# A change to a kernel

A Trainium2 kernel in raw Bass. Each change is traced through the code before it is run; then its result is given, and at the end why.

## The inputs

From the reference program:

~~~python
D_MODEL = 1024
BATCH = 1
SEQ = 128
DEPTH = 2
DEC_BATCH = 1
DEC_SEQ = 256
PAST_LEN = 128
GRID_W = 64
N_MIXERS = 2
N_RWKV_LAYERS = (DEPTH + 1) // 2
N_NA_LAYERS = DEPTH // 2
HEAD_DIM = 64
N_HEADS = D_MODEL // HEAD_DIM
DECAY_LORA = 64
ICLR_LORA = 64
GATE_LORA = 128
WIN_ROWS = 8
WIN_COLS = 16
N_GROUPS = 4
EXPERTS_PER_GROUP = 4
N_EXPERTS = N_GROUPS * EXPERTS_PER_GROUP
TOP_K_IN_GROUP = 2
D_EXPERT = 256
N_MOD = 6
NORM_EPS = 1e-6
GN_EPS = 64e-5
ATTN_BLOCK = 128
kernel_name = 'bidir_rwkv7_natten_hmoe_step'
~~~

The reference program's inputs, by name, type and shape:

~~~text
x_prompt: float32 [1, 128, 1024]
x_sample: float32 [1, 256, 1024]
c: float32 [1, 1024]
state_rwkv: float32 [1, 1, 2, 16, 64, 64]
cache_na_k: float32 [1, 1, 128, 16, 64]
cache_na_v: float32 [1, 1, 128, 16, 64]
c_ctx: float32 [1024]
norm_mix: float32 [2, 1024]
norm_ffn: float32 [2, 1024]
ada_w: float32 [2, 1024, 6144]
ada_b: float32 [2, 6144]
rwkv_mu: float32 [1, 6, 1024]
rwkv_w_r: float32 [1, 1024, 1024]
rwkv_w_k: float32 [1, 1024, 1024]
rwkv_w_v: float32 [1, 1024, 1024]
rwkv_w_o: float32 [1, 1024, 1024]
rwkv_w0: float32 [1, 2, 1024]
rwkv_w1: float32 [1, 2, 1024, 64]
rwkv_w2: float32 [1, 2, 64, 1024]
rwkv_a0: float32 [1, 2, 1024]
rwkv_a1: float32 [1, 2, 1024, 64]
rwkv_a2: float32 [1, 2, 64, 1024]
rwkv_g1: float32 [1, 1024, 128]
rwkv_g2: float32 [1, 128, 1024]
rwkv_k_k: float32 [1, 1024]
rwkv_k_a: float32 [1, 1024]
rwkv_r_k: float32 [1, 16, 64]
rwkv_lnx_g: float32 [1, 1024]
rwkv_lnx_b: float32 [1, 1024]
na_w_qkv: float32 [1, 1024, 3072]
na_w_o: float32 [1, 1024, 1024]
na_rpb: float32 [1, 16, 15, 31]
moe_w_grp: float32 [2, 1024, 4]
moe_b_grp: float32 [2, 4]
moe_w_exp: float32 [2, 1024, 16]
moe_b_exp: float32 [2, 16]
moe_w1: float32 [2, 16, 1024, 256]
moe_w3: float32 [2, 16, 1024, 256]
moe_w2: float32 [2, 16, 256, 1024]
final_norm: float32 [1024]
~~~

## The kernel

This version passes the check below. Parts that the changes do not touch are left out, as marked.

~~~python
from contextlib import ExitStack
import numpy as np
import concourse.bass as bass
from concourse import mybir
F32 = mybir.dt.float32
BF16 = mybir.dt.bfloat16
I32 = mybir.dt.int32
ALU = mybir.AluOpType
ACT = mybir.ActivationFunctionType
AX = mybir.AxisListType
P = 128
D = 1024
DC = D // P
CTX, LAT = 128, 256
T = CTX + LAT
NT = T // P
H, HD = 16, 64
NS = 6
PIECE = 2048
NE, DE = 16, 256
BT = 64
OVER = 2 * T // (BT + 1)
BLOCKS = NE + OVER
PAIRS = (BLOCKS + 1) // 2
THRESHOLDS = T // BT - 1
NOWHERE = 1 << 20
PAIR = [(0, 1), (2, 3)] + [(4 + j, NE + j) for j in range(OVER)] + [(NE - 1,)]
# ... lines 28 to 35 left out
V_NMIX, V_NFFN, V_FIN, V_C, V_CCTX, V_MU, V_KK, V_KA, V_RK = 0, 16, 32, 40, 48, 56, 104, 112, 120
# ... lines 37 to 39 left out
S_Y, S_PF, S_PB, S_AF, S_AB, S_R, S_K, S_V, S_NKK = range(9)
# ... lines 41 to 58 left out
    earlier = s[:, None] < s[None, :]
# ... lines 60 to 90 left out
class Kernel:
    def __init__(self, nc, a, ctx):
# ... lines 93 to 100 left out
        self.ws = sb("ws", [P, 2 * 4864])
        self.ident = sb("ident", [P, P])
# ... lines 103 to 122 left out
        self.psum = ctx.enter_context(nc.psum_tensor("psum", [P, 8, 512], F32))
        self.side = [self.slab[:, i, D:D + PIECE] for i in (S_PB, S_AF, S_K, S_V, S_NKK, S_PF)]
        self.side_in = nc.alloc_semaphore(name="side_in")
        self.ring_in = [nc.alloc_semaphore(name=f"ring_in{i}") for i in range(NS)]
# ... lines 127 to 130 left out
    def sem(self, name):
        self.phase_sems.append(self.nc.alloc_semaphore(name=name))
        return self.phase_sems[-1]
    def block(self):
        def run(body):
            with self.nc.Block() as block:
                body(block)
            self.nc.clear_and_free_semaphores(self.phase_sems)
            self.nc.all_engine_barrier()
            self.phase_sems = []
        return run
    def act3(self, s):
        return self.slab[:, s, 0:DC * T].rearrange("p (c t) -> p c t", c=DC)
    def tok3(self, s):
        return self.slab[:, s, 0:NT * D].rearrange("p (n d) -> p n d", n=NT)
# ... lines 146 to 189 left out
def load_piece(k, eng, n, first=0):
    if n >= len(k.plan) or k.plan[n] is None:
        return
    slot, before = n % NS, n - NS
    while before >= first and k.plan[before] is None and before not in k.used:
        before -= NS
    if before >= first and before in k.used:
        sem, value = k.used[before]
        eng.wait_ge(sem, value)
    for dst, src in k.plan[n](slot):
        eng.dma_start(dst, src).then_inc(k.ring_in[slot], 16)
def load_side(k, eng, layer, pieces):
    for i in pieces:
        name, e = (("moe_w1", "moe_w3", "moe_w2")[i // 2], PAIR[SIDE][i % 2])
        eng.dma_start(k.side[i], k.a[name][layer][e].rearrange("(p c) n -> p (c n)", p=P)).then_inc(k.side_in, 16)
def take_piece(k, eng, n):
    eng.wait_ge(k.ring_in[n % NS], k.arrival[n])
    return k.ring[:, n % NS, :]
def prefetch(k, eng, first, last):
    for n in range(first + NS, last + NS):
        load_piece(k, eng, n, first)
# ... lines 211 to 215 left out
def phase_inputs(k):
# ... lines 217 to 229 left out
    def _(block):
        @block.sync
        def _(sp):
            sp.dma_start(k.ident[:], a["c_ident"]).then_inc(consts_in, 16)
            for n, at, m in rvecs[0:5]:
                sp.dma_start(rows[0][at:at + m, :], flat(a[n])).then_inc(vec_in, 16)
            for n in range(pieces):
                load_piece(k, sp, n)
# ... lines 238 to 258 left out
        def _(pool):
            nc.gpsimd.memset(k.silu_c[:, :, 2:32], 0.0).then_inc(sig_c, 1)
            nc.gpsimd.memset(k.eps[:], EPS).then_inc(sig_c, 1)
            pool.wait_ge(masks_in, 96)
            nc.gpsimd.tensor_copy(k.causal[:].rearrange("p d k t -> p (d k t)"), masks[:, 0:4 * P]).then_inc(sig_c, 1)
            nc.gpsimd.tensor_copy(k.level[:].rearrange("p d l t -> p (d l t)"), masks[:, 4 * P:]).then_inc(sig_c, 1)
# ... lines 265 to 282 left out
        def _(dve):
            dve.wait_ge(vec_t, 1)
            nc.vector.tensor_copy(k.vec[:], vp).then_inc(vec_ok, 1)
            dve.wait_ge(vec_ok, 1)
            nc.vector.tensor_scalar(k.omka[:], k.vec[:, V_KA:V_KA + 8], -1.0, 1.0, ALU.mult, ALU.add).then_inc(x_half, 1)
            dve.wait_ge(x_t, 8)
            nc.vector.tensor_copy(x3[:, 0:4, :], k.psum[:, 0:4, 0:T]).then_inc(x_half, 1)
# ... lines 290 to 295 left out
class Norm:
    ACT_PART, POOL_PART, DVE_PART = (0, 2, 4, 6), (1, 3, 5), (7,)
    SQ = 5000
    def __init__(self, k, name, x_slab, h_slab, tmp_slab, v_gain, mod_at, banks):
        self.k, self.mod_at = k, mod_at
        names = ("squared", "added", "summed", "rooted", "inverted", "spread", "scaled", "gained", "moved")
        (self.squared, self.added, self.summed, self.rooted, self.inverted, self.spread, self.scaled, self.gained, self.moved) = (
            k.sem(f"{name}_{n}") for n in names)
# ... lines 304 to 307 left out
        self.total, self.sq = k.ws[:, at:at + T], [k.ws[:, at + T * (i + 1):at + T * (i + 2)] for i in range(2)]
# ... lines 309 to 312 left out
    def square(self, act, c):
# ... lines 314 to 316 left out
        self.k.nc.scalar.activation(dst, self.x[:, c, :], ACT.Square).then_inc(self.squared, 1)
    def add(self, dve, c):
        dve.wait_ge(self.squared, c + 1)
        if c > 1:
            dve.wait_ge(self.added, c - 1)
        self.k.nc.vector.tensor_tensor(self.total, self.total, self.sq[c % 2], ALU.add).then_inc(self.added, 1)
    def mean_of_total(self, pe, sums=DC - 1):
# ... lines 324 to 327 left out
        last.then_inc(self.summed, 1)
    def mean_of(self, c, squares):
        for n in range(NT):
            last = self.k.nc.tensor.matmul(self.ms[:, n:n + 1], squares[:, P * n:P * n + P], self.k.mean[:, 0:1],
                                           start=c == 0 and n == 0, stop=c == DC - 1 and n == NT - 1)
        last.then_inc(self.summed, 1)
    def warm_root(self):
        self.k.nc.scalar.activation(self.warm, self.k.eps[:], ACT.Sqrt).then_inc(self.moved, 1)
    def take_root(self, act, sums):
        act.wait_ge(self.summed, sums)
        self.k.nc.scalar.activation(self.root, self.ms, ACT.Sqrt, bias=self.k.eps[:]).then_inc(self.rooted, 1)
    def invert(self, dve):
        dve.wait_ge(self.rooted, 1)
        self.k.nc.vector.reciprocal(self.inverse, self.root).then_inc(self.inverted, 1)
    def broadcast(self, pe):
        pe.wait_ge(self.inverted, 1)
        for n in range(NT):
            last = self.k.nc.tensor.matmul(self.rstd[:, P * n:P * n + P], self.inverse[:, n:n + 1].to_broadcast([P, P]), self.k.ident[:],
                                           start=True, stop=True)
        last.then_inc(self.spread, 1)
    def scale(self, dve):
        dve.wait_ge(self.spread, 1)
        for c in range(DC):
            self.k.nc.vector.tensor_tensor(self.tmp[:, c, :], self.x[:, c, :], self.rstd, ALU.mult).then_inc(self.scaled, 1)
    def gains(self):
        at = self.mod_at + DC
        self.k.nc.vector.scalar_tensor_tensor(self.gs, self.k.mod[:, at:at + DC, :], 1.0,
                                              self.gain.unsqueeze(2).to_broadcast([P, DC, 2]), ALU.add, ALU.mult).then_inc(self.gained, 1)
    def shift_act(self, act, part):
        act.wait_ge(self.gained, 1)
        for c in part:
            act.wait_ge(self.scaled, c + 1)
            for s, (t0, t1) in enumerate(((0, CTX), (CTX, T))):
                self.k.nc.scalar.activation(self.h[:, c, t0:t1], self.tmp[:, c, t0:t1], ACT.Identity,
                                            bias=self.k.mod[:, self.mod_at + c, s:s + 1], scale=self.gs[:, c, s:s + 1]).then_inc(self.moved, 1)
    def shift_on(self, eng, ops, part):
        eng.wait_ge(self.gained, 1)
        for c in part:
            eng.wait_ge(self.scaled, c + 1)
            for s, (t0, t1) in enumerate(((0, CTX), (CTX, T))):
                ops.tensor_scalar(self.h[:, c, t0:t1], self.tmp[:, c, t0:t1], self.gs[:, c, s:s + 1],
                                  self.k.mod[:, self.mod_at + c, s:s + 1], ALU.mult, ALU.add).then_inc(self.moved, 1)
    def scale_final(self, dve):
        dve.wait_ge(self.spread, 1)
# ... lines 372 to 374 left out
def phase_ada(k):
    nc = k.nc
    first = k.taken
# ... lines 378 to 381 left out
    norm = Norm(k, "mix0", S_Y, S_PF, S_NKK, V_NMIX, 0, (2, 3))
    squares = k.act3(S_AF)
    @k.block()
    def _(block):
# ... lines 386 to 403 left out
        def _(sp):
            prefetch(k, sp, first, first + DC - 2)
        @block.scalar
        def _(act):
            norm.warm_root()
            for g in range(4):
                nc.scalar.activation(squares[:, 2 * g:2 * g + 2, :], norm.x[:, 2 * g:2 * g + 2, :], ACT.Square).then_inc(norm.squared, 1)
            norm.take_root(act, 1)
            act.wait_ge(multiplied, DC)
            nc.scalar.copy(rows, k.psum[:, 0, :]).then_inc(copied, 1)
            norm.shift_act(act, (0, 1, 2))
        @block.gpsimd
        def _(pool):
            norm.shift_on(pool, nc.gpsimd, (3, 4))
        @block.vector
        def _(dve):
            for i, m in enumerate((4, 2)):
                dve.wait_ge(norm.squared, 4) if i == 0 else dve.wait_ge(norm.added, 1)
                nc.vector.tensor_tensor(squares[:, 0:m, :], squares[:, 0:m, :], squares[:, m:2 * m, :], ALU.add).then_inc(norm.added, 1)
            dve.wait_ge(norm.added, 2)
            nc.vector.tensor_tensor(norm.total, squares[:, 0, :], squares[:, 1, :], ALU.add).then_inc(norm.added, 1)
# ... lines 425 to 428 left out
            nc.vector.tensor_tensor(k.mod[:, 0:16, :].rearrange("p (g t) s -> p g t s", g=4), acc,
                                    bias.unsqueeze(3).to_broadcast([P, 4, 4, 2]), ALU.add).then_inc(added, 1)
# ... lines 431 to 433 left out
def phase_rwkv_project(k):
    nc = k.nc
    first = k.taken
# ... lines 437 to 444 left out
    zeros, zero_ok, zero_out = k.slab[:, S_NKK, 0:512], k.sem("zero_ok"), k.sem("zero_out")
# ... lines 446 to 449 left out
    def _(block):
        @block.vector
        def _(dve):
# ... lines 453 to 458 left out
            for g in range(2):
                nc.vector.scalar_tensor_tensor(dx[:, 4 * g:4 * g + 4, :], dx[:, 4 * g:4 * g + 4, :], 0.5,
                                               h[:, 4 * g:4 * g + 4, :], ALU.mult, ALU.subtract).then_inc(step, 1)
# ... lines 462 to 508 left out
        def _(sp):
            for n in range(first + NS - 2, first + NS):
                load_piece(k, sp, n, n)
            prefetch(k, sp, first, first + 14)
        @block.gpsimd
        def _(pool):
            nc.gpsimd.memset(zeros, 0.0).then_inc(zero_ok, 1)
# ... lines 516 to 521 stand in the diff
                                  zeros.rearrange("p (u t) -> p u t", u=4)).then_inc(zero_out, 16)
            act.wait_ge(proj, 1)
            nc.scalar.activation(t1, bank(0)[:, 0:T], ACT.Tanh).then_inc(read_out, 1)
            act.wait_ge(proj, 2)
# ... lines 526 to 532 left out
                    nc.scalar.copy(dst[:, c, :], bank(o)[:, 0:T]).then_inc(read_out, 1)
                    o += 1
            for j in range(4):
                for n in range(NT):
# ... lines 537 to 543 stand in the diff
    k.taken += 1
    names = ("z_done", "z_read", "consts2_in", "scanned", "kk_scaled", "kk_squared", "kk_summed", "kk_copied", "kk_rooted",
             "kk_floored", "kk_inverse", "cast_done", "nkk_ok", "state_in", "state_turned", "state_ok", "edges_ok", "mid_ok",
# ... lines 547 to 552 left out
    norm2, norm, inverse = (k.ws[0:H, 2200 + T * i:2200 + T * i + T] for i in range(3))
    mid = [k.ws[:, 3356 + 24 * d:3356 + 24 * d + 24] for d in range(2)]
    state = k.ws[0:HD, 3410:3410 + 2 * D]
    k3, kk, sq = k.act3(S_K), k.act3(S_NKK), k.act3(S_AF)
    rates = k.p4(S_Y)
# ... lines 558 to 560 left out
    def _(block):
        @block.tensor
        def _(pe):
# ... lines 564 to 577 left out
            for c in range(DC):
                pe.wait_ge(kk_squared, c + 1)
                last = nc.tensor.matmul(k.psum[0:H, 6, 0:T], k.headsum[:, c, :], sq[:, c, :], start=c == 0, stop=c == DC - 1)
# ... lines 581 to 596 left out
        def _(sp):
            sp.dma_start(reset, k.a["c_reset"]).then_inc(consts2, 16)
            sp.dma_start(k.ws[0:H, 1160:1160 + D], k.a["c_headcast"]).then_inc(consts2, 16)
            sp.dma_start(state.rearrange("i (e h j) -> i e h j", e=2, h=H),
                         k.a["state_rwkv"][0, 0].rearrange("e h i j -> i e h j")).then_inc(state_in, 16)
            for i in range(4):
                load_ada(k, sp, i)
            prefetch(k, sp, first, first + 1)
        @block.scalar
        def _(act):
# ... lines 607 to 614 left out
            for c in range(DC):
                act.wait_ge(kk_scaled, c + 1)
                nc.scalar.activation(sq[:, c, :], kk[:, c, :], ACT.Square).then_inc(kk_squared, 1)
# ... lines 618 to 632 left out
        def _(dve):
# ... lines 634 to 643 left out
            for d in range(2):
# ... lines 645 to 648 left out
                nc.vector.tensor_tensor(p, p, mid[d].unsqueeze(2).to_broadcast([P, DC * NT, P + 1]), ALU.subtract).then_inc(centred, 1)
# ... lines 650 to 657 left out
            for d, (e, n) in enumerate(((k.ep0, 1), (k.epe, 2))):
                nc.vector.tensor_tensor(k.s0t[:, d, :, :], k.psum[:, d, :].rearrange("p (c i) -> p c i", c=DC),
                                        e[:, d, :, n:n + 1].to_broadcast([P, DC, HD]), ALU.mult).then_inc(state_ok, 1)
# ... lines 661 to 663 left out
ADA = [(0, j) for j in range(4, 12)] + [(1, j) for j in range(12)]
ADA_SLOTS = (5, 0, 1, 2)
def load_ada(k, eng, i):
    n, half = divmod(i, 2)
    layer, j = ADA[n]
    src = k.a["ada_w"][layer].rearrange("(c p) n -> p c n", p=P)[:, 4 * half:4 * half + 4, 512 * j:512 * j + 512]
    eng.dma_start(k.ring[:, ADA_SLOTS[i % 4], :].rearrange("p (c n) -> p c n", c=4), src).then_inc(k.ada_in[i % 4], 16)
def phase_scan(k):
# ... lines 672 to 690 left out
    ROUNDS = [(step, q) for step in range(3) for q in range(4)]
    LAST = ROUNDS[-1]
# ... lines 693 to 745 left out
    def _(block):
# ... lines 747 to 932 left out
        def _(act):
# ... lines 934 to 959 left out
            def mod_copy(r):
                for n, o in blocks(r):
                    layer, j = ADA[n]
# ... lines 963 to 1004 left out
        def _(dve):
# ... lines 1006 to 1048 left out
            for step, q in ROUNDS:
# ... lines 1050 to 1058 left out
                for i, l in enumerate(LEVELS):
                    for d, b in enumerate(D2):
# ... lines 1061 to 1063 left out
                        nc.vector.tensor_tensor(b.t1.rearrange("p u (b m) -> p u b m", m=1 << l), src,
                                                mask.unsqueeze(1).to_broadcast([P, 4, 64 >> l, 1 << l]), ALU.mult).then_inc(t_ok[d], 1)
# ... lines 1066 to 1110 left out
        def _(pool):
# ... lines 1112 to 1116 left out
            def solve(r):
                pool.wait_ge(small_in, 32 * r + 32)
                pool.wait_ge(rest_ok[0], 2 * r + 2)
                for j in range(1, 15):
# ... lines 1121 to 1124 left out
                    nc.gpsimd.tensor_tensor(scratch[:, 0:n, 0:j], small[:, j + 1:16, j:j + 1].to_broadcast([64, n, j]),
                                            small[:, j:j + 1, 0:j].to_broadcast([64, n, j]), ALU.mult).then_inc(solved, 1)
# ... lines 1127 to 1146 left out
            for step, q in ROUNDS:
                odd = q % 2
                r = 4 * step + q
                for d, b in enumerate(D2):
                    n = TILE[step][d]
                    pool.wait_ge(y_ok[d], 2 * r + 2)
                    nc.gpsimd.tensor_copy(b.v.rearrange("p c e n -> p (c e n)"),
                                          k.tok3(S_V)[:, n, bass.ds(256 * q, 256)]).then_inc(staged[d], 1)
# ... lines 1155 to 1229 left out
def phase_rwkv_out(k):
    nc = k.nc
    first = k.taken
# ... lines 1233 to 1243 left out
    y, sq, tb = k.act3(S_Y), k.act3(S_PF), k.act3(S_PB)
    norm, router_in = Norm(k, "ffn0", S_AB, S_Y, S_PF, V_NFFN, 24, (3, 4)), k.sem("ffn0_router_in")
    af, ab, r3, k3, v3, xt, x = (k.act3(S_AF), k.act3(S_AB), k.act3(S_R), k.act3(S_K), k.tok3(S_V), k.tok3(S_NKK), k.act3(S_AB))
    @k.block()
    def _(block):
# ... lines 1249 to 1323 left out
        def _(pool):
            for g in range(4):
                nc.gpsimd.tensor_tensor(tb[:, 2 * g:2 * g + 2, :], af[:, 2 * g:2 * g + 2, :], ab[:, 2 * g:2 * g + 2, :], ALU.add).then_inc(rates_sum, 1)
            norm.shift_on(pool, nc.gpsimd, Norm.POOL_PART)
        @block.scalar
        def _(act):
            for c in range(DC):
                act.wait_ge(less_mean, c + 1)
                nc.scalar.activation(sq[:, c, :], y[:, c, :], ACT.Square).then_inc(y_squared, 1)
# ... lines 1333 to 1351 left out
        def _(dve):
# ... lines 1353 to 1394 left out
            norm.shift_on(dve, nc.vector, Norm.DVE_PART)
def load_router(k, layer, eng, sem):
# ... lines 1397 to 1399 left out
    for n, lo, hi in (("grp", 0, 4), ("exp", 4, 20)):
        eng.dma_start(w[:, :, lo:hi], a["moe_w_" + n][layer].rearrange("(c p) n -> p c n", p=P)).then_inc(sem, 16)
        eng.dma_start(bias[:, lo:hi], a["moe_b_" + n][layer].partition_broadcast(P)).then_inc(sem, 16)
    eng.dma_start(k.ws[:, 180:192], a["c_order"]).then_inc(sem, 16)
    eng.dma_start(k.ws[:, 1024:1024 + P + 2 * NT + THRESHOLDS + 2 * PAIRS], a["c_count"]).then_inc(sem, 16)
def phase_router(k, layer, h_slab):
# ... lines 1406 to 1408 left out
    (padded, part_done, part_ok, logit_done, logit_ok, step, group, exps, rows_turned, rows_read, rows_out,
     chosen, ranked, rank_ok, placed, listed, top_ok) = (k.sem(f"router{layer}_{n}") for n in names)
    h, rows = k.act3(h_slab), k.tok3(S_R)
# ... lines 1412 to 1418 left out
    listed_as = k.ws[:, 1024 + P + 2 * NT + THRESHOLDS:1024 + P + 2 * NT + THRESHOLDS + 2 * PAIRS]
    at = [192]
    def buf(*shape):
        n = int(np.prod(shape))
        v = k.ws[:, at[0]:at[0] + n]
        at[0] += n
        names = "abcd"[:len(shape)]
        return v if len(shape) == 1 else v.rearrange(f"p ({' '.join(names)}) -> p {' '.join(names)}",
                                                     **dict(zip(names, shape)))
    G5 = NG + 1
    lg, gexp, gsum = buf(NT, 20), buf(NT, 4), buf(NT)
    m1, m2, top = (buf(NT * G5) for _ in range(3))
    d1, d2, d3, mark, one1, one2, both4 = (buf(NT * G5, EPG) for _ in range(7))
    m2_g, m2_of, e2, den = buf(NT, NG), buf(NT), buf(NT), buf(NT)
    at[0] = 1200
# ... lines 1434 to 1444 stand in the diff
    five = lg.rearrange("p n (g j) -> p (n g) j", g=G5)
    rel, one_g = (v.rearrange("p (n g) j -> p n g j", n=NT)[:, :, 0, :] for v in (d1, one1))
    in_group = [v.rearrange("p (n g) j -> p n g j", n=NT)[:, :, 1:G5, :] for v in (one1, one2)]
    def wide(v, n=4):
        return v.unsqueeze(2).to_broadcast([P, v.shape[1], n])
    @k.block()
    def _(block):
        @block.sync
        def _(sp):
            load_side(k, sp, layer, range(5, 6))
            for n in range(NT):
                sp.wait_ge(rows_read, 2 * n + 2)
                sp.dma_start(a["h_rows"][P * n:P * n + P, :], rows[:, n, :]).then_inc(rows_out, 16)
            sp.wait_ge(rows_out, 16 * NT)
        @block.tensor
        def _(pe):
            def turn_rows(i):
# ... lines 1462 to 1464 left out
                for c in range(4):
                    last = nc.tensor.transpose(k.psum[:, 3 + i % 4, P * c:P * c + P], h[:, 4 * g + c, P * n:P * n + P], k.ident[:])
# ... lines 1467 to 1481 left out
            for n in range(NT):
                for m in range(n + 1):
                    nc.tensor.matmul(k.psum[:, 7, NE * n:NE * n + NE], k.causal[:, 0, 0, :] if m == n else ones,
# ... lines 1485 to 1495 left out
        def _(act):
            for i in range(2 * NT):
                act.wait_ge(rows_turned, i + 1)
                nc.scalar.copy(rows[:, i // 2, :].rearrange("t (c p) -> t p c", c=DC)[:, 64 * (i % 2):64 * (i % 2) + 64, :],
                               k.psum[:, 3 + i % 4, :].rearrange("t (p c) -> t p c", c=DC)).then_inc(rows_read, 1)
            act.wait_ge(group, 1)
            nc.scalar.activation(gexp, rel, ACT.Exp).then_inc(exps, 1)
            act.wait_ge(top_ok, 1)
            nc.scalar.activation(e2, m2_of, ACT.Exp).then_inc(exps, 1)
        @block.gpsimd
        def _(pool):
            nc.gpsimd.memset(w[:, :, 20:32], 0.0).then_inc(padded, 1)
            nc.gpsimd.memset(ones, 1.0).then_inc(chosen, 1)
            nc.gpsimd.memset(minus, -1.0).then_inc(padded, 1)
            nc.gpsimd.memset(over[:, 0:1], 0.0).then_inc(padded, 1)
        @block.vector
        def _(dve):
# ... lines 1513 to 1524 left out
            nc.vector.tensor_tensor(lg, k.psum[:, 1, 0:NT * 20].rearrange("p (n j) -> p n j", n=NT),
                                    bias.unsqueeze(1).to_broadcast([P, NT, 20]), ALU.add).then_inc(logit_ok, 1)
            dve.wait_ge(logit_ok, 1)
            then(nc.vector.tensor_reduce(m1, five, AX.X, ALU.max))
            nc.vector.tensor_tensor(d1, five, wide(m1), ALU.subtract).then_inc(group, 1)
# ... lines 1530 to 1542 left out
            total, rank = k.psum[:, 7, 3 * NE:4 * NE], k.psum[:, 7, 0:NT * NE].rearrange("p (n e) -> p n e", n=NT)
            dve.wait_ge(padded, 3)
            then(nc.vector.tensor_tensor(beyond, total.unsqueeze(2).to_broadcast([P, NE, THRESHOLDS]),
                                         bound.unsqueeze(1).to_broadcast([P, NE, THRESHOLDS]), ALU.is_gt))
            then(nc.vector.tensor_reduce(over[:, 1:1 + NE], beyond, AX.X, ALU.add))
            then(nc.vector.tensor_tensor_scan(off, over[:, 0:NE], minus, float(NE), ALU.add, ALU.add))
            then(nc.vector.tensor_copy(whole, rank))
            then(nc.vector.tensor_scalar(whole, whole, BT.bit_length() - 1, None, ALU.logical_shift_right))
            then(nc.vector.scalar_tensor_tensor(pos, whole, -float(BT), rank, ALU.mult, ALU.add))
            then(nc.vector.scalar_tensor_tensor(blk, whole, 1.0, off.unsqueeze(1).to_broadcast([P, NT, NE]), ALU.mult, ALU.add))
            then(nc.vector.scalar_tensor_tensor(blk, rank, float(BT), blk, ALU.is_ge, ALU.mult))
            then(nc.vector.tensor_tensor(blk, blk, count[:, 0:NE].unsqueeze(1).to_broadcast([P, NT, NE]), ALU.add))
            for i, src in enumerate((pos, blk)):
                then(nc.vector.tensor_tensor(prod[:, i], pick.rearrange("p k n e -> p k (n e)"),
                                             src.rearrange("p n e -> p (n e)").unsqueeze(1).to_broadcast([P, 2, NT * NE]), ALU.mult))
            nc.vector.tensor_reduce(where.rearrange("p s m -> p (s m)"), prod.rearrange("p s k (n e) -> p (s k n) e", e=NE),
                                    AX.X, ALU.add).then_inc(rank_ok, 1)
            dve.wait_ge(rank_ok, 1)
            then(nc.vector.tensor_tensor(in_blk, listed_as.unsqueeze(1).to_broadcast([P, 2 * NT, 2 * PAIRS]),
                                         where[:, 1].unsqueeze(2).to_broadcast([P, 2 * NT, 2 * PAIRS]), ALU.is_equal))
            nc.vector.tensor_tensor(in_blk, in_blk, row_id.unsqueeze(2).to_broadcast([P, 2 * NT, 2 * PAIRS]), ALU.mult).then_inc(placed, 1)
            nc.vector.tensor_tensor(in_pos, count[:, 0:BT].unsqueeze(1).to_broadcast([P, 2 * NT, BT]),
                                    where[:, 0].unsqueeze(2).to_broadcast([P, 2 * NT, BT]), ALU.is_equal).then_inc(placed, 1)
            then(nc.vector.tensor_tensor(m2_g, m2.rearrange("p (n g) -> p n g", n=NT)[:, :, 1:G5], one_g, ALU.mult))
            nc.vector.tensor_reduce(m2_of, m2_g, AX.X, ALU.add).then_inc(top_ok, 1)
            then(nc.vector.scalar_tensor_tensor(over_at, off, 1.0 - NE, count[:, 0:NE], ALU.add, ALU.add))
            then(nc.vector.tensor_tensor(flags, count[:, 0:OVER].unsqueeze(2).to_broadcast([P, OVER, NE]),
                                         over_at.unsqueeze(1).to_broadcast([P, OVER, NE]), ALU.is_ge))
            then(nc.vector.tensor_reduce(found, flags, AX.X, ALU.add))
            then(nc.vector.tensor_reduce(total_over, over[:, 1:1 + NE], AX.X, ALU.add))
            dve.wait_ge(listed, 1)
            rows_at = k.psum[:, 2, 0:PAIRS]
            then(nc.vector.tensor_scalar(missing, rows_at, 0.5, float(NOWHERE), ALU.is_lt, ALU.mult))
            then(nc.vector.tensor_scalar(second, rows_at, T + 0.5, -float(T), ALU.is_ge, ALU.mult))
# ... lines 1577 to 1579 left out
            then(nc.vector.tensor_scalar(unused, count[:, 0:OVER], total_over, float(NOWHERE), ALU.is_ge, ALU.mult))
            then(nc.vector.scalar_tensor_tensor(found, found, float(P), unused, ALU.mult, ALU.add))
            then(nc.vector.tensor_scalar(k.overflow_rows, found, row_id[:, 0:1], NE * P * layer - P - 1.0, ALU.add, ALU.add))
            dve.wait_ge(exps, 2)
            then(nc.vector.tensor_reduce(gsum, gexp, AX.X, ALU.add))
            then(nc.vector.scalar_tensor_tensor(den, e2, 1.0, gsum, ALU.add, ALU.mult))
# ... lines 1586 to 1593 stand in the diff
    k.taken += len(ringed)
    names = ("gathered0", "gathered1", "y_out0", "y_out1", "turned", "turn_read", "h_done", "silu_ok", "hid_ok", "flipped", "flip_ok",
             "y_done", "y_half0", "y_half1")
# ... lines 1597 to 1602 stand in the diff
    ys = [k.slab[:, i, 2 * D:3 * D] for i in (S_Y, S_R)]
    silu, hid, turned_hid = ([k.ws[:, at + 256 * i:at + 256 * i + 256] for i in range(2)] for at in (2048, 3072, 4096))
    def groups(s):
        return range(len(PAIR[s]))
    def parts(s):
        return BT * len(PAIR[s])
    def h_bank(s, kind):
        return 7 if kind else 2 + s % 2
    def side_at(s, kind, g):
        return 2 * kind + g if s == SIDE else 3 * (s % 2) + kind
    side_used = {}
    def taken(pe, s, kind, g):
        if (s, kind, g) in ringed:
            return take_piece(k, pe, first + ringed.index((s, kind, g)))
        i = side_at(s, kind, g)
        if s == SIDE:
            pe.wait_ge(k.side_in, 16 * NS * (layer + 1))
# ... lines 1620 to 1622 left out
    def spent(s, kind, g, event):
        if (s, kind, g) in ringed:
            k.used[first + ringed.index((s, kind, g))] = event
        else:
            side_used[s, side_at(s, kind, g)] = event
    @k.block()
    def _(block):
        @block.tensor
        def _(pe):
            def turn(s):
# ... lines 1633 to 1636 left out
                for c in range(DC):
                    last = nc.tensor.transpose(k.psum[:, c // 4, P * (c % 4):P * (c % 4) + n],
                                               rows[s % 2][0:n, P * c:P * c + P], k.ident[0:n, 0:n])
                last.then_inc(turned, 1)
# ... lines 1641 to 1648 stand in the diff
                            last = nc.tensor.matmul(k.psum[BT * g:BT * g + BT, h_bank(s, kind), 0:DE],
                                                    cols_[s % 2][:, c, BT * g:BT * g + BT], w[g][:, c, :],
                                                    start=c == 0, stop=c == DC - 1)
                    last.then_inc(h_done, 1)
                    for g in groups(s):
                        spent(s, kind, g, (h_done, 2 * s + kind + 1))
            def flip(s):
                n = parts(s)
                pe.wait_ge(hid_ok, s + 1)
                if s:
                    pe.wait_ge(flip_ok, s)
                for f in range(2):
                    at = 256 * (s % 2) + P * f
                    last = nc.tensor.transpose(k.psum[:, 4, at:at + n], hid[s % 2][0:n, P * f:P * f + P], k.ident[0:n, 0:n])
                last.then_inc(flipped, 1)
            def outer(s):
                w = [taken(pe, s, 2, g).rearrange("p (f n) -> p f n", f=2) for g in groups(s)]
                pe.wait_ge(flip_ok, s + 1)
                if s:
                    pe.wait_ge(y_half0, s)
                    pe.wait_ge(y_half1, s)
                for half in range(2):
                    for f in range(2):
                        for g in groups(s):
                            last = nc.tensor.matmul(k.psum[BT * g:BT * g + BT, 5 + half, :],
                                                    turned_hid[s % 2][:, P * f + BT * g:P * f + BT * g + BT],
                                                    w[g][:, f, 512 * half:512 * half + 512], start=f == 0, stop=f == 1)
# ... lines 1676 to 1681 stand in the diff
                if s + 1 < PAIRS:
# ... lines 1683 to 1691 stand in the diff
                n = parts(s)
                if s >= 2:
                    pool.wait_ge(turned, s - 1)
# ... lines 1695 to 1697 left out
            def put(s):
                n = parts(s)
                pool.wait_ge(y_half0, s + 1)
                pool.wait_ge(y_half1, s + 1)
                nc.gpsimd.indirect_dma_start(a["y_rows"], bass.IndirectOffsetOnAxis(ap=k.block_rows[0:n, s:s + 1], axis=0),
                                             ys[s % 2][0:n, :], None, bounds_check=2 * T - 1, oob_is_err=False).then_inc(y_out[s % 2], 16)
            def overflow(s):
                for kind in range(3):
                    i = side_at(s, kind, 1)
                    pool.wait_ge(*side_used[max(s - 2, SIDE), i])
                    table = a[("moe_w1", "moe_w3", "moe_w2")[kind]].rearrange("l e (p c) n -> (l e p) (c n)", p=P)
                    j = PAIR[s][1] - NE
                    nc.gpsimd.indirect_dma_start(k.side[i], None, table,
                                                 bass.IndirectOffsetOnAxis(ap=k.overflow_rows[:, j:j + 1], axis=0),
                                                 bounds_check=2 * NE * P - 1, oob_is_err=False).then_inc(over_in[i], 16)
            gather(0)
            gather(1)
            for s in range(PAIRS):
                if s:
                    put(s - 1)
                if s + 2 < PAIRS:
# ... lines 1719 to 1727 stand in the diff
                n = parts(s)
                act.wait_ge(turned, s + 1)
                if s >= 2:
# ... lines 1731 to 1735 left out
            for s in range(PAIRS):
                n = parts(s)
                act.wait_ge(h_done, 2 * s + 1)
                if s >= 2:
                    act.wait_ge(hid_ok, s - 1)
                nc.scalar.activation(silu[s % 2][0:n], k.psum[0:n, h_bank(s, 0), 0:DE], ACT.Silu).then_inc(silu_ok, 1)
                if s + 1 < PAIRS:
                    turn_out(s + 1)
                act.wait_ge(y_done, 2 * s + 1)
# ... lines 1745 to 1752 stand in the diff
                dve.wait_ge(h_done, 2 * s + 2)
                if s >= 2:
                    dve.wait_ge(flipped, s - 1)
                nc.vector.tensor_tensor(hid[s % 2][0:n].rearrange("s (f q) -> s q f", f=2), silu[s % 2][0:n].rearrange("s (q f) -> s q f", f=2),
                                        k.psum[0:n, h_bank(s, 1), 0:DE].rearrange("s (q f) -> s q f", f=2), ALU.mult).then_inc(hid_ok, 1)
# ... lines 1758 to 1760 left out
                nc.vector.tensor_copy(turned_hid[s % 2].rearrange("q (f s) -> q f s", f=2)[:, :, 0:n],
                                      k.psum[:, 4, 256 * (s % 2):256 * (s % 2) + 256].rearrange("q (f s) -> q f s", f=2)[:, :, 0:n]).then_inc(flip_ok, 1)
                dve.wait_ge(y_done, 2 * s + 2)
# ... lines 1764 to 1830 stand in the diff
    first = k.taken
    k.taken += 12
    proj, read_out, kt_done, kt_ok, stored = (k.sem("qkv_" + n) for n in ("done", "read", "kt_done", "kt_ok", "stored"))
# ... lines 1834 to 1837 left out
    h, q3, k3, v3 = k.act3(S_Y), k.act3(S_PF), k.act3(S_PB), k.tok3(S_V)
# ... lines 1839 to 1842 left out
    slabs = k.slab[:, S_R:S_K + 1, :].rearrange("p s n -> p (s n)")
# ... lines 1844 to 1849 left out
    def _(block):
# ... lines 1851 to 1877 left out
        def _(sp):
            sp.dma_start(k_tok, a["cache_na_k"][0, 0].rearrange("t h d -> t (h d)")).then_inc(ctx_in, 16)
            sp.dma_start(v_tok, a["cache_na_v"][0, 0].rearrange("t h d -> t (h d)")).then_inc(ctx_in, 16)
            prefetch(k, sp, first, first + 12)
            sp.wait_ge(kt_ok, 1)
            sp.dma_start(a["new_k"][0, 0].rearrange("t h d -> t (h d)"), new_k).then_inc(stored, 16)
            sp.wait_ge(read_out, 28)
            sp.dma_start(a["new_v"][0, 0].rearrange("t h d -> t (h d)"), v3[:, 0, :]).then_inc(stored, 16)
            sp.wait_ge(stored, 32)
# ... lines 1887 to 1911 left out
        def _(dve):
            nc.vector.memset(k.ws[0:H, 1024:1024 + 15 * P], 0.0).then_inc(padded, 1)
            dve.wait_ge(kt_done, 1)
            nc.vector.tensor_copy(new_k.rearrange("p (b n) -> p b n", b=2), k.psum[:, 6:8, :]).then_inc(kt_ok, 1)
            dve.wait_ge(bias_in, 192)
            dve.wait_ge(cap_in, 16)
            for g in range(4):
                part = bias[:, 4 * g:4 * g + 4].rearrange("p h e n -> p (h e) n")
                nc.vector.tensor_tensor(part, part, cap.unsqueeze(1).to_broadcast([P, 24, GRID]), ALU.min).then_inc(capped, 1)
            dve.wait_ge(kc_done, 1)
            nc.vector.tensor_copy(kc.rearrange("p c t -> p (c t)").rearrange("p (b n) -> p b n", b=2), k.psum[:, 6:8, :]).then_inc(kc_ok, 1)
def phase_attention(k):
# ... lines 1924 to 1954 left out
    def _(block):
# ... lines 1956 to 2059 left out
        def _(dve):
# ... lines 2061 to 2087 left out
            def put(c):
                dve.wait_ge(o_done, c + 1)
                o = k.psum[:, 6 + c % 2, :]
                nc.vector.tensor_copy(ot[:, c, CTX:T].rearrange("p (r n) -> p r n", n=GRID),
                                      o[:, 0:LAT].rearrange("p (r n) -> p r n", n=GRID)[:, :, ::-1]).then_inc(o_ok, 1)
                nc.vector.tensor_copy(ot[:, c, 0:CTX], o[:, LAT:LK]).then_inc(o_ok, 1)
# ... lines 2094 to 2105 left out
def phase_na_out(k):
    nc = k.nc
    first = k.taken
# ... lines 2109 to 2111 left out
    norm, router_in = Norm(k, "ffn1", S_AB, S_Y, S_PF, V_NFFN + 8, 72, (0, 1)), k.sem("ffn1_router_in")
# ... lines 2113 to 2129 left out
        def _(sp):
            load_router(k, 1, sp, router_in)
            load_side(k, sp, 1, range(5))
            for n in (first + 10, first + 11):
                load_piece(k, sp, n, n)
            for n in range(first + 6, first + 10):
                load_piece(k, sp, n, first)
            sp.wait_ge(router_in, 112)
        @block.scalar
        def _(act):
            norm.warm_root()
            for m in range(DC):
                act.wait_ge(added, 2 * m + 2)
                norm.square(act, m)
            norm.take_root(act, 1)
            norm.shift_act(act, Norm.ACT_PART)
        @block.gpsimd
        def _(pool):
            norm.shift_on(pool, nc.gpsimd, Norm.POOL_PART)
# ... lines 2149 to 2160 left out
def phase_store(k, y_slab, out_slab):
    nc = k.nc
    turned, read_out, stored = (k.sem("store_" + n) for n in ("turned", "read", "stored"))
    y, out = k.act3(y_slab), k.tok3(out_slab)
    @k.block()
    def _(block):
        @block.tensor
        def _(pe):
            for n in range(NT):
                for g in range(2):
                    for c in range(4):
                        last = nc.tensor.transpose(k.psum[:, 2 * n + g, P * c:P * c + P], y[:, 4 * g + c, P * n:P * n + P], k.ident[:])
                    last.then_inc(turned, 1)
        @block.vector
        def _(dve):
            for n in range(NT):
                for g in range(2):
                    dve.wait_ge(turned, 2 * n + g + 1)
                    nc.vector.tensor_copy(out[:, n, 512 * g:512 * g + 512], k.psum[:, 2 * n + g, :]).then_inc(read_out, 1)
        @block.sync
        def _(sp):
            for n in range(NT):
                sp.wait_ge(read_out, 2 * n + 2)
                dst = k.a["y_prompt"][0] if n == 0 else k.a["y_sample"][0, P * (n - 1):P * n, :]
                sp.dma_start(dst, out[:, n, :]).then_inc(stored, 16)
            sp.wait_ge(stored, 48)
# ... lines 2187 to 2193 left out
def program(nc, a, ctx):
    k = Kernel(nc, a, ctx)
    add_pieces(k)
    steps = [
        lambda: phase_inputs(k),
        lambda: phase_ada(k),
        lambda: phase_rwkv_project(k),
        lambda: phase_rwkv_rates(k),
# ... lines 2202 to 2215 stand in the diff
        s()
    return k
def kernel(**inputs):
# ... lines 2219 to 2223 left out
    for n, x in {**given, **constants()}.items():
        arrays[n] = x
        a[n] = nc.dram_tensor(n, x.shape, F32, kind="ExternalInput").ap()
    for n, shape in OUTPUTS:
        a[n] = nc.dram_tensor(n, shape, F32, kind="ExternalOutput").ap()
    a["h_rows"] = nc.dram_tensor("h_rows", (T, D), F32, kind="Internal").ap()
    a["y_rows"] = nc.dram_tensor("y_rows", (2 * T, D), F32, kind="Internal").ap()
    a["scratch"] = nc.dram_tensor("scratch", (H, 15, P), F32, kind="Internal").ap()
    a["bands"] = nc.dram_tensor("bands", (2, 4 * 8320), F32, kind="Internal").ap()
    a["inverses"] = nc.dram_tensor("inverses", (2, 2, 4 * 16512), F32, kind="Internal").ap()
    with ExitStack() as ctx:
        program(nc, a, ctx)
    got = run_bass_kernel_spmd(nc, [arrays], core_ids=[0]).results[0]
    return tuple(got[n] for n, _ in OUTPUTS)
~~~

## The check

Each version is built for the chip and then run in the instruction-level simulator with its race detector on. The run must end, and the outputs must be finite and agree with the reference within bounds. A version can fail by a data race, a semaphore race, a deadlock, NaN or inf, wrong values, a read of memory that it has not written, or a refusal by the build. The simulator fills memory that was never written with NaN and refuses most reads of bytes that still belong to an earlier tile.

## Change 1, to the kernel above

~~~diff
--- before.py
+++ after.py
@@ -516,6 +516,8 @@
         @block.scalar
         def _(act):
             act.wait_ge(zero_ok, 1)
+            act.dma_start(k.a["y_rows"].rearrange("(p a) (b n) -> p (a b) n", p=P, n=512),
+                          zeros.unsqueeze(1).to_broadcast([P, 4 * T // P, 512])).then_inc(zero_out, 16)
             for d in range(2):
                 for i in range(2):
                     act.dma_start(k.a["inverses"][d, i].rearrange("(u n) -> u n", u=4)[:, 0:P * P].rearrange("u (s t) -> s u t", t=P),
@@ -537,7 +539,7 @@
                     act.wait_ge(proj, o + 1)
                     nc.scalar.copy(v3[:, n, 256 * j:256 * j + 256], bank(o)[:, 0:256]).then_inc(read_out, 1)
                     o += 1
-            act.wait_ge(zero_out, 64)
+            act.wait_ge(zero_out, 80)
 def phase_rwkv_rates(k):
     nc = k.nc
     first = k.taken
@@ -1434,11 +1436,11 @@
     pick = buf(2, NT, NE)
     left, blk, pos = (buf(NT, NE) for _ in range(3))
     whole = left.bitcast(I32)
-    prod, where = buf(2, 2, NT * NE), buf(2, 2 * NT)
+    prod, where = buf(2, 2, NT * NE), k.ws[:, WHERE_AT:WHERE_AT + 4 * NT].rearrange("p (s m) -> p s m", s=2)
     over, over_at, off, flags = buf(1 + NE), buf(NE), buf(NE), buf(OVER, NE)
     found, unused, total_over = buf(OVER), buf(OVER), buf(1)
     missing, row_f, second = buf(PAIRS), buf(PAIRS), buf(PAIRS)
-    in_pos, in_blk = buf(2 * NT, BT), buf(2 * NT, 2 * PAIRS)
+    in_pos, in_blk = k.ws[:, POS_AT:POS_AT + 2 * NT * BT].rearrange("p (m r) -> p m r", m=2 * NT), buf(2 * NT, 2 * PAIRS)
     beyond, minus = buf(NE, THRESHOLDS), buf(NE)
     both, ones = k.ones16[:, P:P + NT * NE], k.ones16[:, 0:P]
     weight = k.ws[:, WEIGHT_AT:WEIGHT_AT + 2 * NT].rearrange("p (k n) -> p k n", k=2)
@@ -1586,8 +1588,9 @@
             then(nc.vector.reciprocal(weight[:, 0], den))
             then(nc.vector.tensor_tensor(weight[:, 1], weight[:, 0], e2, ALU.mult))
 ROUTER_W = 6400
+WHERE_AT, POS_AT, LAST_AT = 7200, 7220, 7620
 WEIGHT_AT = 1192
-def phase_moe(k, layer):
+def phase_moe(k, layer, x_slab, name, v_gain, mod_at):
     nc, a = k.nc, k.a
     first = k.taken
     ringed = [(s, kind, g) for s, pair in enumerate(PAIR) if s != SIDE for kind in range(3) for g, b in enumerate(pair) if b < NE]
@@ -1597,6 +1600,20 @@
     gathered0, gathered1, y_out0, y_out1, turned, turn_read, h_done, silu_ok, hid_ok, flipped, flip_ok, y_done, y_half0, y_half1 = (
         k.sem(f"moe{layer}_{n}") for n in names)
     over_in = [k.sem(f"moe{layer}_over_in{i}") for i in range(NS)]
+    fetched = [k.sem(f"moe{layer}_fetched{n}") for n in range(NT)]
+    names = ("late_ok", "weight_ok", "spread", "spread_ok", "spread_turned", "last_ok", "weighed", "summed", "y_turned", "x_added")
+    late_ok, weight_ok, spread, spread_ok, spread_turned, last_ok, weighed, summed, y_turned, x_added = (
+        k.sem(f"moe{layer}_{n}") for n in names)
+    got = [k.tok3(S_K), k.tok3(S_V)]
+    x = k.act3(x_slab)
+    norm = Norm(k, name, x_slab, S_Y, S_PF, v_gain, mod_at, (0, 1))
+    weight = k.ws[:, WEIGHT_AT:WEIGHT_AT + 2 * NT]
+    in_pos = k.ws[:, POS_AT:POS_AT + 2 * NT * BT].rearrange("p (m r) -> p m r", m=2 * NT)
+    block_of = k.ws[:, WHERE_AT + 2 * NT:WHERE_AT + 4 * NT]
+    at_last = k.ws[:, LAST_AT:LAST_AT + 2 * NT]
+    by_token = k.ws[:, LAST_AT + 16:LAST_AT + 16 + NT * BT].rearrange("p (n r) -> p n r", n=NT)
+    by_row = k.ws[0:BT, LAST_AT + 240:LAST_AT + 240 + T]
+    LAST = PAIRS - 1
     gathered, y_out = (gathered0, gathered1), (y_out0, y_out1)
     rows = [k.slab[:, S_R, D * i:D * i + D] for i in range(2)]
     cols_ = [k.slab[:, S_Y, D * i:D * i + D].rearrange("p (c s) -> p c s", c=DC) for i in range(2)]
@@ -1641,8 +1658,8 @@
             def inner(s):
                 pe.wait_ge(turn_read, 2 * s + 2)
                 for kind in range(2):
-                    if kind and s:
-                        pe.wait_ge(hid_ok, s)
+                    if kind:
+                        pe.wait_ge(*((hid_ok, s) if s else (last_ok, 1)))
                     w = [piece_cols(taken(pe, s, kind, g)) for g in groups(s)]
                     for c in range(DC):
                         for g in groups(s):
@@ -1676,6 +1693,12 @@
                     last.then_inc(y_done, 1)
                 for g in groups(s):
                     spent(s, 2, g, (y_done, 2 * s + 2))
+            def last_rows():
+                pe.wait_ge(spread_ok, NT)
+                for n in range(NT):
+                    last = nc.tensor.transpose(k.psum[0:BT, 7, P * n:P * n + P], by_token[:, n, :], k.ident[:])
+                last.then_inc(spread_turned, 1)
+            last_rows()
             turn(0)
             for s in range(PAIRS):
                 inner(s)
@@ -1683,9 +1706,32 @@
                     turn(s + 1)
                 flip(s)
                 outer(s)
+            for c in range(DC):
+                if c in (0, 4):
+                    pe.wait_ge((y_half0, y_half1)[c // 4], PAIRS)
+                nc.tensor.matmul(k.psum[:, c, 0:T], ys[LAST % 2][0:BT, P * c:P * c + P], by_row, start=True, stop=False)
+            for n in range(NT):
+                pe.wait_ge(summed, n + 1)
+                for c in range(DC):
+                    last = nc.tensor.matmul(k.psum[:, c, P * n:P * n + P], got[1][:, n, P * c:P * c + P], k.ident[:],
+                                            start=False, stop=n == NT - 1)
+                    if n == NT - 1:
+                        last.then_inc(y_turned, 1)
+            pe.wait_ge(x_added, 4)
+            for c in range(DC):
+                pe.wait_ge(norm.squared, c + 1)
+                norm.mean_of(c, norm.total if c == 0 else norm.sq[c % 2])
+            norm.broadcast(pe)
         @block.sync
         def _(sp):
-            prefetch(k, sp, first, first + len(ringed))
+            prefetch(k, sp, first, first + len(ringed) - 3)
+            for parity, puts in ((0, (LAST + 1) // 2), (1, LAST // 2)):
+                sp.wait_ge(y_out[parity], 16 * puts)
+            for n in range(NT):
+                for i in range(2):
+                    sp.dma_start(got[i][:, n, :], a["y_rows"][T * i + P * n:T * i + P * n + P, :]).then_inc(fetched[n], 16)
+            for n in range(first + len(ringed) - 3, first + len(ringed)):
+                load_piece(k, sp, n + NS, first)
         @block.gpsimd
         def _(pool):
             def gather(s):
@@ -1719,9 +1765,8 @@
                     gather(s + 2)
                 if 2 <= s + 1 < PAIRS - 1:
                     overflow(s + 1)
-            put(PAIRS - 1)
-            pool.wait_ge(y_out0, 16 * ((PAIRS + 1) // 2))
-            pool.wait_ge(y_out1, 16 * (PAIRS // 2))
+            pool.wait_ge(y_out0, 16 * ((LAST + 1) // 2))
+            pool.wait_ge(y_out1, 16 * (LAST // 2))
         @block.scalar
         def _(act):
             def turn_out(s):
@@ -1745,8 +1790,30 @@
                 if s >= 2:
                     act.wait_ge(y_out[s % 2], 16 * (s // 2))
                 nc.scalar.copy(ys[s % 2][0:n, 0:512], k.psum[0:n, 5, :]).then_inc(y_half0, 1)
+            norm.warm_root()
+            for c in range(DC):
+                act.wait_ge(x_added, 2 * c + 2)
+                if c >= 3:
+                    act.wait_ge(norm.summed, c - 1)
+                nc.scalar.activation(norm.total if c == 0 else norm.sq[c % 2], x[:, c, :], ACT.Square).then_inc(norm.squared, 1)
+            norm.take_root(act, DC)
+            if mod_at is not None:
+                norm.shift_act(act, (0, 2, 4, 5))
         @block.vector
         def _(dve):
+            nc.vector.tensor_scalar(at_last, block_of, float(PAIR[LAST][0]), None, ALU.is_equal).then_inc(late_ok, 1)
+            dve.wait_ge(late_ok, 1)
+            nc.vector.tensor_tensor(at_last, at_last, weight, ALU.mult).then_inc(late_ok, 1)
+            dve.wait_ge(late_ok, 2)
+            nc.vector.tensor_tensor(weight, weight, at_last, ALU.subtract).then_inc(weight_ok, 1)
+            for n in range(NT):
+                nc.vector.tensor_scalar(by_token[:, n, :], in_pos[:, n, :], at_last[:, n:n + 1], None, ALU.mult).then_inc(spread, 1)
+            for n in range(NT):
+                dve.wait_ge(spread, n + 1)
+                nc.vector.scalar_tensor_tensor(by_token[:, n, :], in_pos[:, NT + n, :], at_last[:, NT + n:NT + n + 1], by_token[:, n, :],
+                                               ALU.mult, ALU.add).then_inc(spread_ok, 1)
+            dve.wait_ge(spread_turned, 1)
+            nc.vector.tensor_copy(by_row, k.psum[0:BT, 7, 0:T]).then_inc(last_ok, 1)
             for s in range(PAIRS):
                 n = parts(s)
                 dve.wait_ge(silu_ok, s + 1)
@@ -1764,67 +1831,23 @@
                 if s >= 2:
                     dve.wait_ge(y_out[s % 2], 16 * (s // 2))
                 nc.vector.tensor_copy(ys[s % 2][0:n, 512:D], k.psum[0:n, 6, :]).then_inc(y_half1, 1)
-def phase_moe_out(k, layer, x_slab, name, v_gain, mod_at):
-    nc, a = k.nc, k.a
-    fetched = [k.sem(f"moe{layer}_fetched{n}") for n in range(NT)]
-    weighed, summed, y_turned, x_added = (k.sem(f"moe{layer}_{n}") for n in ("weighed", "summed", "y_turned", "x_added"))
-    got = [k.tok3(S_R), k.tok3(S_PF)]
-    x = k.act3(x_slab)
-    norm = Norm(k, name, x_slab, S_Y, S_PF, v_gain, mod_at, (0, 1))
-    weight = k.ws[:, WEIGHT_AT:WEIGHT_AT + 2 * NT].rearrange("p (k n) -> p k n", k=2)
-    @k.block()
-    def _(block):
-        @block.sync
-        def _(sp):
-            for n in range(NT):
-                for i in range(2):
-                    sp.dma_start(got[i][:, n, :], a["y_rows"][T * i + P * n:T * i + P * n + P, :]).then_inc(fetched[n], 16)
-        @block.tensor
-        def _(pe):
-            for n in range(NT):
-                pe.wait_ge(summed, n + 1)
-                for c in range(DC):
-                    last = nc.tensor.transpose(k.psum[:, c, P * n:P * n + P], got[1][:, n, P * c:P * c + P], k.ident[:])
-                    if n == NT - 1:
-                        last.then_inc(y_turned, 1)
-            pe.wait_ge(x_added, 4)
-            for c in range(DC):
-                pe.wait_ge(norm.squared, c + 1)
-                norm.mean_of(c, norm.total if c == 0 else norm.sq[c % 2])
-            norm.broadcast(pe)
-        @block.scalar
-        def _(act):
-            norm.warm_root()
-            for c in range(DC):
-                act.wait_ge(x_added, 2 * c + 2)
-                if c >= 3:
-                    act.wait_ge(norm.summed, c - 1)
-                nc.scalar.activation(norm.total if c == 0 else norm.sq[c % 2], x[:, c, :], ACT.Square).then_inc(norm.squared, 1)
-            norm.take_root(act, DC)
-            if mod_at is not None:
-                norm.shift_act(act, Norm.ACT_PART)
-        @block.gpsimd
-        def _(pool):
-            if mod_at is not None:
-                norm.shift_on(pool, nc.gpsimd, Norm.POOL_PART)
-        @block.vector
-        def _(dve):
+            dve.wait_ge(weight_ok, 1)
             for n in range(NT):
                 dve.wait_ge(fetched[n], 32)
-                nc.vector.tensor_scalar(got[0][:, n, :], got[0][:, n, :], weight[:, 0, n:n + 1], None, ALU.mult).then_inc(weighed, 1)
+                nc.vector.tensor_scalar(got[0][:, n, :], got[0][:, n, :], weight[:, n:n + 1], None, ALU.mult).then_inc(weighed, 1)
                 dve.wait_ge(weighed, n + 1)
-                nc.vector.scalar_tensor_tensor(got[1][:, n, :], got[1][:, n, :], weight[:, 1, n:n + 1], got[0][:, n, :],
+                nc.vector.scalar_tensor_tensor(got[1][:, n, :], got[1][:, n, :], weight[:, NT + n:NT + n + 1], got[0][:, n, :],
                                                ALU.mult, ALU.add).then_inc(summed, 1)
+            if mod_at is not None:
+                norm.gains()
             for c in range(DC):
                 dve.wait_ge(y_turned, c + 1)
                 residual(k, dve, x, c, k.psum[:, c, 0:T], 48 * layer + 40, x_added)
+            norm.invert(dve)
             if mod_at is not None:
-                norm.gains()
-                norm.invert(dve)
                 norm.scale(dve)
-                norm.shift_on(dve, nc.vector, Norm.DVE_PART)
+                norm.shift_on(dve, nc.vector, (1, 3, 6, 7))
             else:
-                norm.invert(dve)
                 norm.scale_final(dve)
 def phase_qkv(k):
     nc, a = k.nc, k.a
@@ -2202,14 +2225,12 @@
         lambda: phase_scan(k),
         lambda: phase_rwkv_out(k),
         lambda: phase_router(k, 0, S_Y),
-        lambda: phase_moe(k, 0),
-        lambda: phase_moe_out(k, 0, S_AB, "mix1", V_NMIX + 8, 48),
+        lambda: phase_moe(k, 0, S_AB, "mix1", V_NMIX + 8, 48),
         lambda: phase_qkv(k),
         lambda: phase_attention(k),
         lambda: phase_na_out(k),
         lambda: phase_router(k, 1, S_Y),
-        lambda: phase_moe(k, 1),
-        lambda: phase_moe_out(k, 1, S_AB, "final", V_FIN, None),
+        lambda: phase_moe(k, 1, S_AB, "final", V_FIN, None),
         lambda: phase_store(k, S_Y, S_PF),
     ]
     for s in steps:
~~~

### Trace

1. Hunks in order.
 - rwkv_project: a new ACT-queue DMA zeroes `y_rows`; the final `zero_out` wait goes 64 to 80.
 - router: `where` and `in_pos` move to ws 7200 and 7220.
 - `phase_moe` takes the tail's arguments. It adds `fetched`, ten semaphores, a `Norm`, and ws views at LAST_AT 7620. `got` is now S_K and S_V.
 - `inner`: the first kind 1 waits `last_ok`.
 - PE: `last_rows` in bank 7, then final matmuls into banks 0 to 7.
 - SP: three loads held back behind the fetches.
 - Pool: `put(13)` and the pool's shifts are gone.
 - ACT and DVE get the tail; DVE also gets a prologue; `phase_moe_out` is removed.

2. Constants: OVER = 768 // 65 = 11, BLOCKS = 27, PAIRS = 14, LAST = 13. `PAIR` has 2 + 11 + 1 = 14 entries and `PAIR[13]` is (15,), so `parts(13)` = 64.

3. Zero DMA. The destination `(p a) (b n) -> p (a b) n` has a = 6 and b = 2, strides 1024 and 512, which merge to 12 rows of 512. The source broadcast count is 4*384/128 = 12. The shapes agree. Five DMAs make 80, and `zero_ok` precedes them. The destination names each element once. Whether a hidden line of this phase reuses `zeros` on a partial count is not printed. The phase's end waits for 80, so later puts follow the zeros.

4. Does anything else lie in the new ws ranges? `where` 7200..7212, `in_pos` 7220..7604, `at_last` 7620..7626, `by_token` 7636..7828, `by_row` 7860..8244; ws has 9728 columns. silu, hid and turned_hid end at 4608. `Norm.SQ` is 5000, and three T-wide buffers from there would end at 6152. Router w starts at 6400. The exact Norm addresses and the small router views are on left-out lines, so no collision is shown.

5. Meaning of the last block. For rank < 64, `blk` is `count[:, e]`, so expert 15 gives 15, equal to `float(PAIR[LAST][0])`. `where` is (s, k n), so s = 1 starts at 2*NT, which is `block_of`. `in_pos[:, n]` is choice 0 and `[:, NT + n]` choice 1, matching `weight`'s (k n).

6. DVE prologue: is each same-engine read after write held? `late_ok` 1 precedes the product and `late_ok` 2 precedes both the subtraction and the `by_token` ops. `spread` n+1 precedes each in-place `scalar_tensor_tensor`. `weight_ok` is awaited before the tail reads `weight`. All are held; the Trainium skill's VectorE page says the DRAIN emitted after every DVE op does not make such a read safe, and here waits do.

7. `last_rows`: each transpose takes [128, 64] into `psum[0:64, 7, P*n:...]`. PE waits `spread_ok` 3 and signals; DVE copies bank 7 and raises `last_ok`. PE may meanwhile do `turn(0)` (banks 0, 1) and kind 0 (bank 2). Kind 1 writes bank 7 only after `last_ok` 1. No cycle arises, since DVE's prologue needs nothing from `turn`.

8. Final matmuls: is each bank free?
 - Banks 0, 1: `inner(13)` waited `turn_read` 28.
 - Banks 2, 3: the silu reads precede `hid_ok` 14 through `silu_ok`, and `flip(13)` waits it.
 - Bank 4: `outer(13)` waits `flip_ok` 14.
 - Bank 5: `y_half0` 14 before c = 0.
 - Bank 6: `y_half1` 14 before c = 4.
 - Bank 7: `hid_ok` 14.
 The same two waits cover the written halves of `ys[1]`, features 0:512 for c 0..3 and 512:1024 for c 4..7.

9. Accumulation. `start=True` over columns 0:384 clears bank c's bits and sets them on those columns, on all four quadrants. The later `start=False` identity matmuls add at n = 0, 1, 2. By the Trainium skill's PSUM page, a matmul without `first_mm` adds where the bit is set, so the sum is right. Each bank holds one group. `stop` lands only on the last third; the flag has no observable effect on the chip, and `mean_of` also stops only at its last column. Operands: lhsT `ys[1][0:64, 128]` and rhs `by_row` [64, 384], both at partition 0; then [128, 128] with ident. Both are legal, at most 512 columns. The K = 64 and K = 128 matmuls both begin at row 0, so they are not separate row tiles.

10. Could unused rows of block 15 be NaN? Skipped gather rows keep older data of S_R 0:2048, which the router filled with h rows and earlier gathers kept as h rows. The outputs are finite and meet zeros in `by_row`. Rows of `y_rows` that block 15 would have written are zero in layer 0 and zero or old finite in layer 1, times weight w − w = 0.

11. `got` on S_K and S_V overlaps side[2] and side[3], columns 1024:3072. Can the fetch land while they are in use? SP waits `y_out0` 16*7 = 112 (puts 0, 2, ..., 12) and `y_out1` 16*6 = 96 (1, ..., 11). `put(12)` waits `y_half0` and `y_half1` 13, hence both halves of `outer(12)`. Overflow loads stop at `overflow(12)`, and pair 13 is ringed. The side pieces are dead by then. The puts are also all landed before `y_rows` is read.

12. SP loads. The prefetch stops after n = first + len(ringed) + 2, which needs pair 12's pieces used; the three held loads replace pair 13's. All of pair 13's own pieces come earlier, so there is no cycle. Each `before` is in `k.used` because the tensor body is traced first.

13. Puts. The loop's last trip issues `put(12)`; the pool waits 112 and 96. `ys[1]` at s = 13 is overwritten after `y_out[1]` reaches 16*6 = 96, exactly puts 1 to 11.

14. Tail writes. Shifts write S_Y, which holds cols_ and `ys[0]`. The chain y_out, fetched, summed, y_turned, x_added, squared, rstd, scaled puts them after every reader. S_PF (side[5]) is written by `scale` after the same chain. The residual reads bank c after `y_turned` c+1; `mean_of` enters bank 0 after `x_added` 4, and bank 1 is also drained. `norm.invert` follows the residuals on DVE and waits `rooted`, which needs only PE and ACT. Parts (0,2,4,5) and (1,3,6,7) cover all eight chunks. `gains` runs before either shift.

15. Removed barrier: its orderings are replaced by the SP waits and PE waits of steps 8, 11 and 14.

16. Weighing: no fault appears on the printed lines. The riskiest access is the fetch into S_K and S_V over the side weights, closed by `sp.wait_ge(y_out[parity], 16 * puts)`. The residual risk is hidden ws layout. The forecast is that the version passes.

Verdict before the run: it passes the check (chance of passing: 86 in 100).

### Result

The version passed the check. It also gave the right result on a Trainium2 chip.

## Why change 1 passed

A near version failed with a data race:

~~~text
PsumBankConflict: PSUM bank conflict (core 0): PE WRITE(psum) and the earlier DVE READ(psum) both use PSUM bank 7, partitions 0-31, and nothing orders them: the earlier instruction is DVE instruction #768 and engine PE is only synchronized with DVE instructions through #767.
Prior Instruction I-9046 : DVE TensorCopy wait:S[moe0_spread_turned]>=1 out=[dt.float32@ws_set+7860:[[9728, 64], [1, 384]]] in=[dt.float32@psum_set+3584:[[4096, 64], [1, 384]]]  update:S[moe0_last_ok]++1
[cut]
~~~

From that version to this one:

~~~diff
--- before.py
+++ after.py
@@ -1659,6 +1659,6 @@
                 pe.wait_ge(turn_read, 2 * s + 2)
                 for kind in range(2):
-                    if kind and s:
-                        pe.wait_ge(hid_ok, s)
+                    if kind:
+                        pe.wait_ge(*((hid_ok, s) if s else (last_ok, 1)))
                     w = [piece_cols(taken(pe, s, kind, g)) for g in groups(s)]
                     for c in range(DC):
~~~

The easiest place to break is PSUM bank 7, which is shared by two uses at the start of `phase_moe`. `last_rows` transposes `by_token` into `k.psum[0:BT, 7, ...]`. DVE then copies it with `nc.vector.tensor_copy(by_row, k.psum[0:BT, 7, 0:T]).then_inc(last_ok, 1)`. For kind 1, `h_bank` returns 7, so PE soon writes that bank again.

The near version waited only under `if kind and s`, so pair 0 had no wait on the copy before its kind 1 matmuls. PE had waited for `spread_ok`, which likely explains "only synchronized with DVE instructions through #767"; the copy is #768. The message names that copy, its `moe0_last_ok` update and bank 7. It gives the PE side only as "PE WRITE(psum)"; the changed lines make it likely pair 0's first kind 1 matmul.

Here `pe.wait_ge(*((hid_ok, s) if s else (last_ok, 1)))` holds pair 0 until the copy is complete. For later pairs `hid_ok` covers it, since DVE raises it after reading bank 7. No cycle arises, because the copy needs only `spread_turned`, which PE raises before `turn(0)`.

The deciding rule, stated by the message and by the Trainium skill's PSUM page, is that two engines may not be on one bank and quadrant unordered. That page reports a hardware error and wrong reads. The near version on a chip: not run.

The trace in hindsight. Step 7 decided it: it names the bank 7 transposes, the DVE copy, and that kind 1 writes "only after `last_ok` 1", which is the order the near version lacked. Step 16 ranked the fetch into S_K and S_V as riskier, though its waits recount correctly (112 and 96). Steps 4 and 16 left the hidden `Norm` and router addresses open, and step 3 left a hidden reuse of `zeros` open; the pass shows no fault from them in the run, and the chip result was also right. Step 12's claim that the tensor body is traced first agrees with the printed order.

To carry over. When a prologue borrows a PSUM bank that a pipelined loop also writes, check the loop's first trip: a wait guarded by `if kind and s` skips trip 0, so the bank's last reader there needs some other wait or barrier that covers it.
